# A change to a kernel

A Trainium2 kernel in Tile for eight cores. Each change is traced through the code before it is run; then its result is given, and at the end why.

## The inputs

From the reference program:

~~~python
D_MODEL = 1024
BATCH = 1
SEQ = 512
DEPTH = 1
D_MIX = D_MODEL
D_A = D_MIX // 2
A_GROUPS = 4
A_DH = D_A // A_GROUPS
A_CHUNK = 128
D_B = D_MIX - D_A
B_HEADS = 8
B_DH = D_B // B_HEADS
B_BLOCK = 256
B_TOPK = 3
B_QCHUNK = 64
D_IN_PROJ = 2 * D_A + 3 * D_B
D_PLE = 256
N_GROUPS = 4
EXP_PER_GROUP = 8
N_EXPERTS = N_GROUPS * EXP_PER_GROUP
D_FF_EXP = 256
TOP_K_EXP = 2
MOE_TCHUNK = 2048
EPS = 1e-6
NEG = -1e30
kernel_name = "hymba_gmlp_moba_hiermoe_block"
_drawn_inputs = setup_float32
def setup_float32(seed: int = 0) -> dict:
    key = jax.random.key(0)
    ks = jax.random.split(key, 24)
    f = jnp.float32
    nrm = lambda k, shape, s: jax.random.normal(k, shape, f) * s
    gain = lambda k, shape: 1.0 + 0.05 * jax.random.normal(k, shape, f)
    L = DEPTH
    return {
        "x": jax.random.normal(ks[0], (BATCH, SEQ, D_MODEL), f),
        "p": jax.random.normal(ks[1], (DEPTH, BATCH, SEQ, D_PLE), f),
        "g_mix": gain(ks[2], (L, D_MODEL)),
        "w_in": nrm(ks[3], (L, D_MODEL, D_IN_PROJ), D_MODEL ** -0.5),
        "g_v_a": gain(ks[4], (L, D_A)),
        "w_s": nrm(ks[5], (L, A_GROUPS, A_CHUNK, A_CHUNK), A_CHUNK ** -0.5),
        "b_s": 1.0 + 0.1 * jax.random.normal(ks[6], (L, A_GROUPS, A_CHUNK), f),
        "g_q": gain(ks[7], (L, B_DH)),
        "g_k": gain(ks[8], (L, B_DH)),
        "g_out_a": gain(ks[9], (L, D_A)),
        "g_out_b": gain(ks[10], (L, D_B)),
        "w_out": nrm(ks[11], (L, D_MIX, D_MODEL), D_MIX ** -0.5),
        "g_ffn": gain(ks[12], (L, D_MODEL)),
        "w_group": nrm(ks[13], (L, D_MODEL, N_GROUPS), D_MODEL ** -0.5),
        "w_expert": nrm(ks[14], (L, D_MODEL, N_EXPERTS), D_MODEL ** -0.5),
        "w_gate_e": nrm(ks[15], (L, N_EXPERTS, D_MODEL, D_FF_EXP), D_MODEL ** -0.5),
        "w_up_e": nrm(ks[16], (L, N_EXPERTS, D_MODEL, D_FF_EXP), D_MODEL ** -0.5),
        "w_down_e": nrm(ks[17], (L, N_EXPERTS, D_FF_EXP, D_MODEL), D_FF_EXP ** -0.5),
        "g_ple": gain(ks[18], (L, D_MODEL)),
        "w_ple": nrm(ks[19], (L, D_PLE, D_MODEL), D_PLE ** -0.5),
        "w_ple_gate": nrm(ks[20], (L, D_MODEL, D_MODEL), D_MODEL ** -0.5),
    }
def setup_float32(seed=0):
    import zlib
    import numpy as np
    out = dict(_drawn_inputs(seed))
    spreads = {}
    factors = {'g_ple': 8.0}
    for name, (base, spread) in spreads.items():
        noise = np.random.default_rng([zlib.crc32(name.encode()), seed]).standard_normal(out[name].shape)
        drawn = base * np.exp(spread * noise) if base else spread * noise
        out[name] = __import__('jax').numpy.asarray(drawn.astype(out[name].dtype))
    for name, factor in factors.items():
        out[name] = (out[name] * factor).astype(out[name].dtype)
    return out
def setup_inputs():
    return {k: jnp.asarray(v).astype(jnp.bfloat16) for k, v in setup_float32(0).items()}
~~~

## The kernel

This version passes the check below. Lines that stand in the diff are not repeated here, as marked.

~~~python
import concourse.bass as bass
from concourse import mybir
from concourse.masks import make_identity
BF = mybir.dt.bfloat16
F32 = mybir.dt.float32
U32 = mybir.dt.uint32
AF = mybir.ActivationFunctionType
ALU = mybir.AluOpType
AX = mybir.AxisListType.X
ALL = ("core_a", "core_b", "hbm")
GRP = ("core_a", "core_b")
RG = [list(range(8))]
EPS = 1e-6
NEG = -1e30
def input_shard_spec():
    return {
        "p": (None, None, ALL, None),
        "g_v_a": (None, ALL),
        "w_s": (None, GRP, None, None),
        "b_s": (None, GRP, None),
        "w_gate_e": (None, ALL, None, None),
        "w_up_e": (None, ALL, None, None),
        "w_down_e": (None, ALL, None, None),
    }
def kernel(tc, ins, outs):
    nc = tc.nc
# ... lines 27 to 75 stand in the diff
        iota1 = st([128, 128], BF, "iota1")
# ... lines 77 to 133 stand in the diff
        rsv = st([128, 4], F32, "rsv")
        lnv = st([128, 4], F32, "lnv")
        A.activation(lnv[:], ssv[:], AF.Ln, bias=epst[:, 0:1], scale=1.0 / 128)
# ... lines 137 to 305 stand in the diff
        pTs = st([128, 2, 64], BF, "pTs")
        V.tensor_copy(pTs[:].rearrange("p k t -> p (k t)"), tpp[:, 0:128])
        pp = pm("pp")
        for m in range(8):
            for k in range(2):
# ... lines 311 to 321 stand in the diff
        for j in range(3):
# ... lines 323 to 337 stand in the diff
                    mm = hh * 4 + m
                    for j in range(4):
                        T.matmul(g[:, m * 128:(m + 1) * 128], lhsT=hx[:, j, mm * 128:(mm + 1) * 128], rhs=P[:, e, j], start=j == 0, stop=j == 3)
                if hh:
# ... lines 342 to 423 stand in the diff
~~~

## The check

Each version is built for the chip and then run in the instruction-level simulator with its race detector on. The run must end, and the outputs must be finite and agree with the reference within bounds. A version can fail by a data race, a semaphore race, a deadlock, NaN or inf, wrong values, a read of memory that it has not written, or a refusal by the build. The simulator fills memory that was never written with NaN and refuses most reads of bytes that still belong to an earlier tile. Tile gives a tile its slot at its first write; tiles of one tag take their slots in the order in which the code first writes them, while other ready work may be reordered; a deadlock over slots is found when the kernel is built.

## Change 1, to the kernel above

~~~diff
--- before.py
+++ after.py
@@ -27,49 +27,58 @@
     V, A, G, T, S = nc.vector, nc.scalar, nc.gpsimd, nc.tensor, nc.sync
     pid = S.partition_id()
     pidv = V.partition_id()
-    with tc.sbuf_pool(name="sb", bufs=1) as sb, tc.psum_pool(name="ps", bufs=1) as ps:
-        def st(shape, dt, name):
-            return sb.tile(shape, dt, name=name)
+    vhalf = (pidv % 2) * 64
+    eoff = pidv * 4
+    order = tc.manual_schedule(engines={mybir.EngineType.PE, mybir.EngineType.Activation})
+    with tc.sbuf_pool(name="sb", bufs=1) as sb, tc.psum_pool(name="ps", bufs=1) as ps, order:
+        def st(shape, dt, name, tag=None, bufs=1):
+            if tag is None:
+                return sb.tile(shape, dt, name=name)
+            return sb.tile(shape, dt, name=name, tag=tag, bufs=bufs)
         def pt(name):
             return ps.tile([128, 1024], BF, name=name, tag="t", bufs=2)
         def pm(name):
             return ps.tile([128, 512], F32, name=name, tag="m", bufs=6)
-        x_sb = sb.tile([128, 4, 1024], BF, name="x_sb", tag="x8")
+        g_raw = st([8, 128], BF, "g_raw")
+        A.dma_start(out=g_raw[:], in_=ins["g_mix"][0].rearrange("(k p) -> k p", p=128))
+        x_sb = st([128, 4, 1024], BF, "x_sb", "x8")
         xv = ins["x"][0].rearrange("(n p) d -> p n d", p=128)
         for j in range(4):
-            S.dma_start(out=x_sb[:, j], in_=xv[:, j])
-        w = st([128, 8, 6, 64], BF, "w")
+            A.dma_start(out=x_sb[:, j], in_=xv[:, j])
+        w = st([128, 8, 384], BF, "w")
         W = ins["w_in"][0].rearrange("(k p) c -> p k c", p=128)
         own = pid * 64
-        par = (pid + 1 - 2 * (pid % 2)) * 64
-        for i, off in enumerate((own, 512 + own, 512 + par, 1024 + own, 1536 + own, 2048 + own)):
-            S.dma_start(out=w[:, :, i], in_=W[:, :, bass.ds(off, 64)])
-        g_raw = st([40, 128], BF, "g_raw")
-        V.memset(g_raw[:], 0.0)
-        G.dma_start(out=g_raw[0:8], in_=ins["g_mix"][0].rearrange("(k p) -> k p", p=128))
-        G.dma_start(out=g_raw[32:33, 0:64], in_=ins["g_q"][0:1])
-        G.dma_start(out=g_raw[33:34, 0:64], in_=ins["g_k"][0:1])
-        G.dma_start(out=g_raw[34:35], in_=ins["b_s"][0])
-        ws_raw = st([128, 128], BF, "ws_raw")
-        G.dma_start(out=ws_raw[:], in_=ins["w_s"][0, 0])
-        gv_b = st([128, 64], BF, "gv_b")
-        G.dma_start(out=gv_b[:], in_=ins["g_v_a"][0:1].to_broadcast([128, 64]))
-        G.dma_start(out=g_raw[8:16], in_=ins["g_ffn"][0].rearrange("(k p) -> k p", p=128))
-        G.dma_start(out=g_raw[16:24], in_=ins["g_ple"][0].rearrange("(k p) -> k p", p=128))
-        G.dma_start(out=g_raw[24:32, 0:64], in_=ins["g_out_a"][0].rearrange("(k p) -> k p", p=64))
-        G.dma_start(out=g_raw[24:32, 64:128], in_=ins["g_out_b"][0].rearrange("(k p) -> k p", p=64))
+        S.dma_start(out=w[:, :, 0:64], in_=W[:, :, bass.ds(own, 64)])
+        S.dma_start(out=w[:, :, 64:192], in_=W[:, :, bass.ds(512 + (pid // 2) * 128, 128)])
+        for i in range(3):
+            S.dma_start(out=w[:, :, 192 + i * 64:256 + i * 64], in_=W[:, :, bass.ds(1024 + 512 * i + own, 64)])
         idn = st([128, 128], BF, "idn")
         make_identity(nc, idn[:])
+        r_raw = st([32, 128], BF, "r_raw")
+        V.memset(r_raw[:], 0.0)
+        ws_raw = st([128, 128], BF, "ws_raw")
+        gv_b = st([128, 64], BF, "gv_b")
+        G.dma_start(out=r_raw[24:25, 0:64], in_=ins["g_q"][0:1])
+        G.dma_start(out=r_raw[25:26, 0:64], in_=ins["g_k"][0:1])
+        G.dma_start(out=r_raw[26:27], in_=ins["b_s"][0])
+        G.dma_start(out=ws_raw[:], in_=ins["w_s"][0, 0])
+        G.dma_start(out=gv_b[:], in_=ins["g_v_a"][0:1].to_broadcast([128, 64]))
         cmask = st([128, 128], BF, "cmask")
         V.memset(cmask[:], 0.0)
         G.affine_select(out=cmask[:], in_=cmask[:], compare_op=ALU.is_ge, fill=NEG, base=0,
                         pattern=[[-1, 128]], channel_multiplier=1)
+        G.dma_start(out=r_raw[0:8], in_=ins["g_ffn"][0].rearrange("(k p) -> k p", p=128))
+        G.dma_start(out=r_raw[8:16], in_=ins["g_ple"][0].rearrange("(k p) -> k p", p=128))
+        G.dma_start(out=r_raw[16:24, 0:64], in_=ins["g_out_a"][0].rearrange("(k p) -> k p", p=64))
+        G.dma_start(out=r_raw[16:24, 64:128], in_=ins["g_out_b"][0].rearrange("(k p) -> k p", p=64))
+        epst = st([128, 1], F32, "epst")
+        V.memset(epst[:], EPS)
+        ones = st([128, 128], BF, "ones")
+        V.memset(ones[:], 1.0)
         hones = st([128, 128], BF, "hones")
         V.memset(hones[:], 0.0)
         V.memset(hones[0:64, 0:64], 1.0)
         V.memset(hones[64:128, 64:128], 1.0)
-        ones = st([128, 128], BF, "ones")
-        V.memset(ones[:], 1.0)
         ltri = st([128, 128], BF, "ltri")
         G.affine_select(out=ltri[:], in_=ones[:], compare_op=ALU.is_gt, fill=0.0, base=0,
                         pattern=[[1, 128]], channel_multiplier=-1)
@@ -77,57 +86,84 @@
         G.iota(iota1[:], pattern=[[1, 128]], base=1, channel_multiplier=0, allow_small_or_imprecise_dtypes=True)
         iota32 = st([64, 32], F32, "iota32")
         G.iota(iota32[:], pattern=[[1, 32]], base=0, channel_multiplier=0, allow_small_or_imprecise_dtypes=True)
-        epst = st([128, 1], F32, "epst")
-        V.memset(epst[:], EPS)
-        def rsqrt_mean(out, in_, n):
-            tmp = st(list(out.shape), F32, "rs_tmp")
-            A.activation(tmp[:], in_, AF.Ln, bias=epst[0:out.shape[0], 0:1], scale=1.0 / n)
-            A.activation(out, tmp[:], AF.Exp, scale=-0.5)
-        xT = st([128, 8, 512], BF, "xT")
+        xo_raw = st([64, 1024], BF, "xo_raw")
+        S.dma_start(out=xo_raw[:], in_=ins["x"][0, bass.ds(own, 64)])
+        wo = st([128, 8, 1024], BF, "wo")
+        S.dma_start(out=wo[0:64], in_=ins["w_out"][0, 0:512].rearrange("(r p) d -> p r d", p=64))
+        S.dma_start(out=wo[64:128], in_=ins["w_out"][0, 512:1024].rearrange("(r p) d -> p r d", p=64))
+        wr = st([128, 8, 36], BF, "wr")
+        S.dma_start(out=wr[:, :, 0:32], in_=ins["w_expert"][0].rearrange("(k p) e -> p k e", p=128))
+        S.dma_start(out=wr[:, :, 32:36], in_=ins["w_group"][0].rearrange("(k p) e -> p k e", p=128))
+        p_sb = st([64, 256], BF, "p_sb")
+        S.dma_start(out=p_sb[:], in_=ins["p"][0, 0])
+        wp = st([128, 2, 1024], BF, "wp")
+        S.dma_start(out=wp[:], in_=ins["w_ple"][0].rearrange("(k p) d -> p k d", p=128))
+        wg = st([128, 4, 8, 256], BF, "wg")
+        wu = st([128, 4, 8, 256], BF, "wu")
+        wd = st([128, 4, 2, 1024], BF, "wd")
+        for e in range(4):
+            S.dma_start(out=wg[:, e], in_=ins["w_gate_e"][0, e].rearrange("(k p) f -> p k f", p=128))
+            S.dma_start(out=wu[:, e], in_=ins["w_up_e"][0, e].rearrange("(k p) f -> p k f", p=128))
+            S.dma_start(out=wd[:, e], in_=ins["w_down_e"][0, e].rearrange("(k p) f -> p k f", p=128))
+        wpg = st([128, 8, 1024], BF, "wpg")
+        for h in range(2):
+            S.dma_start(out=wpg[:, 4 * h:4 * h + 4], in_=ins["w_ple_gate"][0, 512 * h:512 * h + 512].rearrange("(k p) d -> p k d", p=128))
+        A.preload_act_table_set("natural_log_exp_and_others")
+        t = pt("gt")
+        T.transpose(t[:, 0:8], g_raw[:], idn[0:8, 0:8])
+        gmx = st([128, 8], F32, "gmx")
+        V.tensor_copy(gmx[:], t[:, 0:8])
+        xT = st([128, 8, 512], BF, "xT", "xT8")
         junk = st([128, 1024], BF, "junk")
         ssx = st([128, 4], F32, "ssx")
-        A.preload_act_table_set("natural_log_exp_and_others")
         for j in range(4):
             t = pt("xt")
             for k in range(8):
                 T.transpose(t[:, k * 128:(k + 1) * 128], x_sb[:, j, k * 128:(k + 1) * 128], idn[:])
-            V.tensor_copy(xT[:, :, j * 128:(j + 1) * 128], t[:].rearrange("p (k q) -> p k q", k=8))
+            V.tensor_tensor(xT[:, :, j * 128:(j + 1) * 128], t[:].rearrange("p (k q) -> p k q", k=8),
+                            gmx[:].unsqueeze(2).to_broadcast([128, 8, 128]), op=ALU.mult)
             A.activation(junk[:], x_sb[:, j], AF.Square, accum_out=ssx[:, j:j + 1])
         rsx = st([128, 4], F32, "rsx")
-        rsqrt_mean(rsx[:], ssx[:], 1024)
-        t = pt("gt")
-        T.transpose(t[:, 0:40], g_raw[:], idn[0:40, 0:40])
-        gT = st([128, 40], F32, "gT")
-        V.tensor_copy(gT[:], t[:, 0:40])
+        lnx = st([128, 4], F32, "lnx")
+        A.activation(lnx[:], ssx[:], AF.Ln, bias=epst[:, 0:1], scale=1.0 / 1024)
+        A.activation(rsx[:], lnx[:], AF.Exp, scale=-0.5)
+        A.preload_act_table(AF.Gelu_apprx_tanh)
+        ga = st([128, 4, 192], BF, "ga")
+        qkv = st([128, 4, 3, 64], BF, "qkv")
+        for i in range(4):
+            a = pm("pa")
+            for k in range(8):
+                T.matmul(a[:, 0:192], lhsT=xT[:, k, i * 128:(i + 1) * 128], rhs=w[:, k, 0:192], start=k == 0, stop=k == 7)
+            A.activation(ga[:, i], a[:, 0:192], AF.Gelu_apprx_tanh, scale=rsx[:, i:i + 1])
+        A.preload_act_table_set("natural_log_exp_and_others")
+        ssqk = st([128, 4, 2], F32, "ssqk")
+        for i in range(4):
+            a = pm("pb")
+            for k in range(8):
+                T.matmul(a[:, 0:192], lhsT=xT[:, k, i * 128:(i + 1) * 128], rhs=w[:, k, 192:384], start=k == 0, stop=k == 7)
+            for q in range(2):
+                A.activation(junk[:, 0:64], a[:, 64 * q:64 * q + 64], AF.Square, scale=rsx[:, i:i + 1], accum_out=ssqk[:, i, q:q + 1])
+            V.tensor_scalar(qkv[:, i].rearrange("p a b -> p (a b)"), a[:, 0:192], rsx[:, i:i + 1], None, op0=ALU.mult)
+        lnq = st([128, 8], F32, "lnq")
+        rsqk = st([128, 4, 2], F32, "rsqk")
+        A.activation(lnq[:], ssqk[:].rearrange("p i a -> p (i a)"), AF.Ln, bias=epst[:, 0:1], scale=1.0 / 64)
+        A.activation(rsqk[:].rearrange("p i a -> p (i a)"), lnq[:], AF.Exp, scale=-0.5)
+        qn = st([128, 4, 2, 64], BF, "qn")
+        V.tensor_tensor(qn[:], qkv[:, :, 0:2], rsqk[:].unsqueeze(3).to_broadcast([128, 4, 2, 64]), op=ALU.mult)
+        t = pt("gt2")
+        T.transpose(t[:, 0:32], r_raw[:], idn[0:32, 0:32])
+        gT = st([128, 32], F32, "gT")
+        V.tensor_copy(gT[:], t[:, 0:32])
         gqk = st([64, 1], F32, "gqk")
-        V.scalar_tensor_tensor(out=gqk[:], in0=gT[0:64, 32:33], scalar=0.125, in1=gT[0:64, 33:34], op0=ALU.mult, op1=ALU.mult)
+        V.scalar_tensor_tensor(out=gqk[:], in0=gT[0:64, 24:25], scalar=0.125, in1=gT[0:64, 25:26], op0=ALU.mult, op1=ALU.mult)
         wst = st([128, 128], BF, "wst")
         G.affine_select(out=ws_raw[:], in_=ws_raw[:], compare_op=ALU.is_ge, fill=0.0, base=0,
                         pattern=[[-1, 128]], channel_multiplier=1)
         t = pt("wt")
         T.transpose(t[:, 0:128], ws_raw[:], idn[:])
         V.tensor_copy(wst[:], t[:, 0:128])
-        xo = st([128, 8, 64], BF, "xo")
-        V.tensor_copy(xo[:], xT[:, :, bass.ds(pidv * 64, 64)])
-        for g in range(2):
-            for k in range(8):
-                V.tensor_scalar(w[:, k, 3 * g:3 * g + 3], w[:, k, 3 * g:3 * g + 3], gT[:, k:k + 1], None, op0=ALU.mult)
-        ga = st([128, 4, 3, 64], BF, "ga")
-        qkv = st([128, 4, 3, 64], BF, "qkv")
-        for i in range(4):
-            a = pm("pa")
-            for k in range(8):
-                T.matmul(a[:, 0:192], lhsT=xT[:, k, i * 128:(i + 1) * 128], rhs=w[:, k, 0:3].rearrange("p a b -> p (a b)"), start=k == 0, stop=k == 7)
-            A.activation(ga[:, i].rearrange("p a b -> p (a b)"), a[:, 0:192], AF.Gelu_apprx_tanh, scale=rsx[:, i:i + 1])
-        A.preload_act_table_set("natural_log_exp_and_others")
-        for i in range(4):
-            a = pm("pb")
-            for k in range(8):
-                T.matmul(a[:, 0:192], lhsT=xT[:, k, i * 128:(i + 1) * 128], rhs=w[:, k, 3:6].rearrange("p a b -> p (a b)"), start=k == 0, stop=k == 7)
-            V.tensor_scalar(qkv[:, i].rearrange("p a b -> p (a b)"), a[:, 0:192], rsx[:, i:i + 1], None, op0=ALU.mult)
-        ycat = st([128, 4, 2, 64], BF, "ycat")
+        gav = ga[:, :, 64:192]
         sqv = st([128, 4, 128], BF, "sqv")
-        gav = ga[:, :, 1:3].rearrange("p i a b -> p i (a b)")
         V.tensor_tensor(sqv[:], gav, gav, op=ALU.mult)
         ssv = st([128, 4], F32, "ssv")
         V.reduce_sum(ssv[:], sqv[:], axis=AX)
@@ -137,169 +173,85 @@
         A.activation(rsv[:], lnv[:], AF.Exp, scale=-0.5)
         vn = st([128, 4, 64], BF, "vn")
         for i in range(4):
-            V.scalar_tensor_tensor(out=vn[:, i], in0=ga[:, i, 1], scalar=rsv[:, i:i + 1], in1=gv_b[:], op0=ALU.mult, op1=ALU.mult)
-        mx = pm("mx")
-        T.matmul(mx[:, 0:256], lhsT=wst[:], rhs=vn[:].rearrange("p i b -> p (i b)"), start=True, stop=True)
-        V.scalar_tensor_tensor(out=ycat[:, :, 0], in0=mx[:, 0:256].rearrange("p (i b) -> p i b", i=4), scalar=gT[:, 34:35], in1=ga[:, :, 0], op0=ALU.add, op1=ALU.mult)
-        sqk = st([128, 4, 2, 64], BF, "sqk")
-        V.tensor_tensor(sqk[:], qkv[:, :, 0:2], qkv[:, :, 0:2], op=ALU.mult)
-        ssqk = st([128, 8], F32, "ssqk")
-        V.reduce_sum(ssqk[:], sqk[:].rearrange("p i a b -> p (i a) b"), axis=AX)
-        lnq = st([128, 8], F32, "lnq")
-        rsqk = st([128, 4, 2], F32, "rsqk")
-        A.activation(lnq[:], ssqk[:], AF.Ln, bias=epst[:, 0:1], scale=1.0 / 64)
-        A.activation(rsqk[:].rearrange("p i a -> p (i a)"), lnq[:], AF.Exp, scale=-0.5)
-        qn = st([128, 4, 2, 64], BF, "qn")
-        V.tensor_tensor(qn[:], qkv[:, :, 0:2], rsqk[:].unsqueeze(3).to_broadcast([128, 4, 2, 64]), op=ALU.mult)
+            V.scalar_tensor_tensor(out=vn[:, i], in0=ga[:, i, bass.ds(64 + vhalf, 64)], scalar=rsv[:, i:i + 1], in1=gv_b[:], op0=ALU.mult, op1=ALU.mult)
         tq = pt("tq")
-        for i in range(4):
-            for a in range(2):
+        for a in range(2):
+            for i in range(4):
                 T.transpose(tq[0:64, a * 512 + i * 128:a * 512 + (i + 1) * 128], qn[:, i, a], idn[:])
         qkT = st([64, 2, 512], BF, "qkT")
+        V.tensor_scalar(qkT[:, 0], tq[0:64, 0:512], gqk[:, 0:1], None, op0=ALU.mult)
         A.activation(qkT[:, 1], tq[0:64, 512:1024], AF.Copy)
-        V.tensor_scalar(qkT[:, 0], tq[0:64, 0:512], gqk[:, 0:1], None, op0=ALU.mult)
         nmx = st([128, 4], F32, "nmx")
         rsum = st([128, 4], F32, "rsum")
         rinv = st([128, 4], F32, "rinv")
+        sc = {}
+        pr = {}
         for i in (3, 2, 1, 0):
             n = (i + 1) * 128
-            s = pm("sc")
+            s = sc[i] = pm("sc")
             T.matmul(s[:, 0:n], lhsT=qkT[:, 0, i * 128:n], rhs=qkT[:, 1, 0:n], start=True, stop=False)
             T.matmul(s[:, i * 128:n], lhsT=idn[:], rhs=cmask[:], start=False, stop=True)
             V.tensor_reduce(nmx[:, i:i + 1], s[:, 0:n], axis=AX, op=ALU.max, negate=True)
-            pr = sb.tile([128, 512], BF, name="pr", tag="pr", bufs=2)
-            A.activation(pr[:, 0:n], s[:, 0:n], AF.Exp, bias=nmx[:, i:i + 1], accum_out=rsum[:, i:i + 1])
-            tp = pt("tp")
+            pr[i] = st([128, n], BF, "pr%d" % i)
+            A.activation(pr[i][:], s[:, 0:n], AF.Exp, bias=nmx[:, i:i + 1], accum_out=rsum[:, i:i + 1])
+            V.reciprocal(rinv[:, i:i + 1], rsum[:, i:i + 1])
+            V.tensor_scalar(pr[i][:], pr[i][:], rinv[:, i:i + 1], None, op0=ALU.mult)
+        mx = pm("mx")
+        T.matmul(mx[:, 0:256], lhsT=wst[:], rhs=vn[:].rearrange("p i b -> p (i b)"), start=True, stop=True)
+        ya = st([128, 4, 64], BF, "ya")
+        V.scalar_tensor_tensor(out=ya[:], in0=mx[:, 0:256].rearrange("p (i b) -> p i b", i=4), scalar=gT[:, 26:27], in1=ga[:, :, 0:64], op0=ALU.add, op1=ALU.mult)
+        yT = st([128, 512], BF, "yT")
+        o = pm("o")
+        prT = st([128, 4, 512], BF, "prT")
+        def pv(i):
             for b in range(i + 1):
-                T.transpose(tp[:, b * 128:(b + 1) * 128], pr[:, b * 128:(b + 1) * 128], idn[:])
-            prT = sb.tile([128, 512], BF, name="prT", tag="prT", bufs=2)
-            V.tensor_copy(prT[:, 0:n], tp[:, 0:n])
-            o = pm("o")
+                T.matmul(o[64:128, i * 128:(i + 1) * 128], lhsT=qkv[:, b, 2], rhs=prT[:, i, b * 128:(b + 1) * 128], start=b == 0, stop=b == i)
+        tp = pt("tp")
+        for i in (3, 2):
             for b in range(i + 1):
-                T.matmul(o[:, 0:64], lhsT=prT[:, b * 128:(b + 1) * 128], rhs=qkv[:, b, 2], start=b == 0, stop=b == i)
-            V.reciprocal(rinv[:, i:i + 1], rsum[:, i:i + 1])
-            V.tensor_scalar(ycat[:, i, 1], o[:, 0:64], rinv[:, i:i + 1], None, op0=ALU.mult)
+                T.transpose(tp[:, (3 - i) * 512 + b * 128:(3 - i) * 512 + (b + 1) * 128], pr[i][:, b * 128:(b + 1) * 128], idn[:])
+            n = (i + 1) * 128
+            if i == 3:
+                V.tensor_copy(prT[:, i, 0:n], tp[:, 0:n])
+            else:
+                A.activation(prT[:, i, 0:n], tp[:, 512:512 + n], AF.Copy)
         ty = pt("ty")
         for i in range(4):
-            T.transpose(ty[:, i * 128:(i + 1) * 128], ycat[:, i].rearrange("p a b -> p (a b)"), idn[:])
-        yT = st([128, 512], BF, "yT")
-        V.tensor_copy(yT[:], ty[:, 0:512])
+            T.transpose(ty[0:64, i * 128:(i + 1) * 128], ya[:, i], idn[:])
+        A.activation(yT[0:64], ty[0:64, 0:512], AF.Copy)
+        pv(3)
+        tp = pt("tp1")
+        for i in (1, 0):
+            for b in range(i + 1):
+                T.transpose(tp[:, (1 - i) * 256 + b * 128:(1 - i) * 256 + (b + 1) * 128], pr[i][:, b * 128:(b + 1) * 128], idn[:])
+        V.tensor_copy(prT[:, 1, 0:256], tp[:, 0:256])
+        V.tensor_copy(prT[:, 0, 0:128], tp[:, 256:384])
+        pv(2)
+        pv(1)
+        pv(0)
+        V.tensor_copy(yT[64:128], o[64:128])
         yr = st([128, 8, 64], BF, "yr")
         with tc.collective(replica_groups=RG, shared_outs=[yr[:]], sems=1) as cc:
             (rv,) = cc.sems
             inc = cc.remote_dma_broadcast_einops(yr[:], yT[:], remote_sem=rv, rearrange="R p (S t) -> S p R t")
             cc.wait_inc(rv, inc, acquire=[yr[:]])
-        wo = st([128, 8, 1024], BF, "wo")
-        S.dma_start(out=wo[0:64], in_=ins["w_out"][0, 0:512].rearrange("(r p) d -> p r d", p=64))
-        S.dma_start(out=wo[64:128], in_=ins["w_out"][0, 512:1024].rearrange("(r p) d -> p r d", p=64))
-        wr = st([128, 8, 36], BF, "wr")
-        S.dma_start(out=wr[:, :, 0:32], in_=ins["w_expert"][0].rearrange("(k p) e -> p k e", p=128))
-        S.dma_start(out=wr[:, :, 32:36], in_=ins["w_group"][0].rearrange("(k p) e -> p k e", p=128))
-        wg = st([128, 4, 8, 256], BF, "wg")
-        wu = st([128, 4, 8, 256], BF, "wu")
-        wd = st([128, 4, 2, 1024], BF, "wd")
-        for e in range(4):
-            S.dma_start(out=wg[:, e], in_=ins["w_gate_e"][0, e].rearrange("(k p) f -> p k f", p=128))
-            S.dma_start(out=wu[:, e], in_=ins["w_up_e"][0, e].rearrange("(k p) f -> p k f", p=128))
-            S.dma_start(out=wd[:, e], in_=ins["w_down_e"][0, e].rearrange("(k p) f -> p k f", p=128))
-        p_sb = st([64, 256], BF, "p_sb")
-        S.dma_start(out=p_sb[:], in_=ins["p"][0, 0])
-        wp = st([128, 2, 1024], BF, "wp")
-        S.dma_start(out=wp[:], in_=ins["w_ple"][0].rearrange("(k p) d -> p k d", p=128))
-        wpg = st([128, 8, 1024], BF, "wpg")
-        for h in range(2):
-            S.dma_start(out=wpg[:, 4 * h:4 * h + 4], in_=ins["w_ple_gate"][0, 512 * h:512 * h + 512].rearrange("(k p) d -> p k d", p=128))
-        def colsum_rsqrt(sq, lhs, n, name):
-            s = pm("cs")
-            for k in range(8):
-                T.matmul(s[:, 0:64], lhsT=lhs[:], rhs=sq[:, k], start=k == 0, stop=k == 7)
+        def bk(g):
+            return g.unsqueeze(2).to_broadcast([128, 8, 64])
+        def bt(r):
+            return r.unsqueeze(1).to_broadcast([128, 8, 64])
+        def colsum_rsqrt(s, n, name):
             ln = st([128, 64], F32, name + "l")
             rs = st([128, 64], F32, name + "r")
             A.activation(ln[:], s[:, 0:64], AF.Ln, bias=epst[:, 0:1], scale=1.0 / n)
             A.activation(rs[:], ln[:], AF.Exp, scale=-0.5)
             return rs
-        def bk(g):
-            return g.unsqueeze(2).to_broadcast([128, 8, 64])
-        def bt(r):
-            return r.unsqueeze(1).to_broadcast([128, 8, 64])
-        ysq = st([128, 8, 64], BF, "ysq")
-        V.tensor_tensor(ysq[:], yr[:], yr[:], op=ALU.mult)
-        rsy = colsum_rsqrt(ysq, hones, 512, "rsy")
-        yg = st([128, 8, 64], F32, "yg")
-        V.tensor_tensor(yg[:], yr[:], bk(gT[:, 24:32]), op=ALU.mult)
-        yn = st([128, 8, 64], BF, "yn")
-        V.tensor_tensor(yn[:], yg[:], bt(rsy[:]), op=ALU.mult)
-        ph = pm("ph")
-        for m in range(8):
-            for r in range(8):
-                T.matmul(ph[:, m * 64:(m + 1) * 64], lhsT=wo[:, r, m * 128:(m + 1) * 128], rhs=yn[:, r], start=r == 0, stop=r == 7)
-        h = st([128, 8, 64], F32, "h")
-        V.tensor_tensor(h[:], ph[:].rearrange("p (m t) -> p m t", m=8), xo[:], op=ALU.add)
-        hsq = st([128, 8, 64], BF, "hsq")
-        A.activation(hsq[:], h[:], AF.Square)
-        rsh = colsum_rsqrt(hsq, ones, 1024, "rsh")
-        hg = st([128, 8, 64], F32, "hg")
-        V.tensor_tensor(hg[:], h[:], bk(gT[:, 8:16]), op=ALU.mult)
-        hn = st([128, 8, 64], BF, "hn")
-        V.tensor_tensor(hn[:], hg[:], bt(rsh[:]), op=ALU.mult)
-        th = pt("th")
+        t = pt("xot")
         for k in range(8):
-            T.transpose(th[0:64, k * 128:(k + 1) * 128], hn[:, k], idn[:])
-        snd = st([64, 1024], BF, "snd")
-        V.tensor_copy(snd[:], th[0:64])
-        hx = st([128, 4, 1024], BF, "hx")
-        with tc.collective(replica_groups=RG, shared_outs=[hx[:]], sems=1) as cc:
-            (rv,) = cc.sems
-            inc = cc.remote_dma_broadcast_einops(hx[:], snd[:], remote_sem=rv, repeat="R (j p) f -> S (R p) j f", sizes={"j": 4})
-            cc.wait_inc(rv, inc, acquire=[hx[:]])
-        pl = pm("pl")
-        for k in range(8):
-            T.matmul(pl[0:64, 0:36], lhsT=hn[:, k], rhs=wr[:, k], start=k == 0, stop=k == 7)
-        lg = st([64, 40], F32, "lg")
-        V.memset(lg[:], NEG)
-        V.tensor_copy(lg[:, 0:36], pl[0:64, 0:36])
-        gm = st([64, 8], F32, "gm")
-        gi = st([64, 8], U32, "gi")
-        V.max(gm[:], lg[:, 32:40])
-        V.max_index(gi[:], gm[:], lg[:, 32:40])
-        ngm = st([64, 1], F32, "ngm")
-        V.tensor_scalar(ngm[:], gm[:, 0:1], -1.0, None, op0=ALU.mult)
-        gex = st([64, 4], F32, "gex")
-        gsum = st([64, 1], F32, "gsum")
-        A.activation(gex[:], lg[:, 32:36], AF.Exp, bias=ngm[:, 0:1], accum_out=gsum[:])
-        gif = st([64, 1], F32, "gif")
-        V.tensor_copy(gif[:], gi[:, 0:1])
-        pen = st([64, 4], F32, "pen")
-        V.tensor_scalar(pen[:], iota32[:, 0:4], gif[:, 0:1], NEG, op0=ALU.not_equal, op1=ALU.mult)
-        em = st([64, 4, 8], F32, "em")
-        V.tensor_tensor(em[:], lg[:, 0:32].rearrange("p (g e) -> p g e", g=4), pen[:].unsqueeze(2).to_broadcast([64, 4, 8]), op=ALU.add)
-        e8 = st([64, 8], F32, "e8")
-        ei = st([64, 8], U32, "ei")
-        emf = em[:].rearrange("p g e -> p (g e)")
-        V.max(e8[:], emf)
-        V.max_index(ei[:], e8[:], emf)
-        eif = st([64, 2], F32, "eif")
-        V.tensor_copy(eif[:], ei[:, 0:2])
-        dl = st([64, 1], F32, "dl")
-        V.tensor_tensor(dl[:], e8[:, 1:2], e8[:, 0:1], op=ALU.subtract)
-        ex = st([64, 1], F32, "ex")
-        A.activation(ex[:], dl[:], AF.Exp)
-        den = st([64, 1], F32, "den")
-        V.scalar_tensor_tensor(out=den[:], in0=ex[:], scalar=1.0, in1=gsum[:], op0=ALU.add, op1=ALU.mult)
-        cw = st([64, 2], F32, "cw")
-        V.reciprocal(cw[:, 0:1], den[:])
-        V.tensor_tensor(cw[:, 1:2], cw[:, 0:1], ex[:], op=ALU.mult)
-        c1 = st([64, 32], F32, "c1")
-        c2 = st([64, 32], F32, "c2")
-        cmb = st([64, 32], BF, "cmb")
-        V.tensor_scalar(c1[:], iota32[:], eif[:, 0:1], cw[:, 0:1], op0=ALU.is_equal, op1=ALU.mult)
-        V.tensor_scalar(c2[:], iota32[:], eif[:, 1:2], cw[:, 1:2], op0=ALU.is_equal, op1=ALU.mult)
-        V.tensor_tensor(cmb[:], c1[:], c2[:], op=ALU.add)
-        cx = st([128, 4, 32], BF, "cx")
-        with tc.collective(replica_groups=RG, shared_outs=[cx[:]], sems=1) as cc:
-            (rv,) = cc.sems
-            inc = cc.remote_dma_broadcast_einops(cx[:], cmb[:], remote_sem=rv, repeat="R (j p) f -> S (R p) j f", sizes={"j": 4})
-            cc.wait_inc(rv, inc, acquire=[cx[:]])
+            T.transpose(t[:, k * 64:(k + 1) * 64], xo_raw[:, k * 128:(k + 1) * 128], idn[0:64, 0:64])
+        xo = st([128, 8, 64], BF, "xo")
+        V.tensor_copy(xo[:].rearrange("p k t -> p (k t)"), t[:, 0:512])
+        for r in range(8):
+            V.tensor_scalar(wo[:, r], wo[:, r], gT[:, 16 + r:17 + r], None, op0=ALU.mult)
         tpp = pt("tpp")
         for k in range(2):
             T.transpose(tpp[:, k * 64:(k + 1) * 64], p_sb[:, k * 128:(k + 1) * 128], idn[0:64, 0:64])
@@ -311,11 +263,102 @@
                 T.matmul(pp[:, m * 64:(m + 1) * 64], lhsT=wp[:, k, m * 128:(m + 1) * 128], rhs=pTs[:, k], start=k == 0, stop=k == 1)
         ple = st([128, 8, 64], BF, "ple")
         A.activation(ple[:].rearrange("p m t -> p (m t)"), pp[:], AF.Copy)
+        wrf = st([128, 8, 36], F32, "wrf")
+        V.tensor_copy(wrf[:], wr[:])
+        ysq = st([128, 8, 64], BF, "ysq", "sq")
+        V.tensor_tensor(ysq[:], yr[:], yr[:], op=ALU.mult)
+        s = pm("cs")
+        for k in range(8):
+            T.matmul(s[:, 0:64], lhsT=hones[:], rhs=ysq[:, k], start=k == 0, stop=k == 7)
+        rsy = colsum_rsqrt(s, 512, "rsy")
+        yn = st([128, 8, 64], BF, "yn")
+        V.tensor_tensor(yn[:], yr[:], bt(rsy[:]), op=ALU.mult)
+        ph = pm("ph")
+        for m in range(8):
+            for r in range(8):
+                T.matmul(ph[:, m * 64:(m + 1) * 64], lhsT=wo[:, r, m * 128:(m + 1) * 128], rhs=yn[:, r], start=r == 0, stop=r == 7)
+        h = st([128, 8, 64], F32, "h")
+        V.tensor_tensor(h[:], ph[:].rearrange("p (m t) -> p m t", m=8), xo[:], op=ALU.add)
+        hg = st([128, 8, 64], BF, "hg")
+        V.tensor_tensor(hg[:], h[:], bk(gT[:, 0:8]), op=ALU.mult)
+        hsq = st([128, 8, 64], BF, "hsq", "sq")
+        A.activation(hsq[:], h[:], AF.Square)
+        th = pt("th")
+        for k in range(8):
+            T.transpose(th[0:64, k * 128:(k + 1) * 128], hg[:, k], idn[:])
+        snd = st([64, 1024], BF, "snd")
+        V.tensor_copy(snd[:], th[0:64])
+        hx = st([128, 4, 1024], BF, "hx")
+        with tc.collective(replica_groups=RG, shared_outs=[hx[:]], sems=1) as cc:
+            (rv,) = cc.sems
+            inc = cc.remote_dma_broadcast_einops(hx[:], snd[:], remote_sem=rv, repeat="R (j p) f -> S (R p) j f", sizes={"j": 4})
+            cc.wait_inc(rv, inc, acquire=[hx[:]])
+        hgf = st([128, 8, 64], F32, "hgf")
+        V.tensor_tensor(hgf[:], h[:], bk(gT[:, 0:8]), op=ALU.mult)
+        ph2 = pm("hs")
+        for k in range(8):
+            T.matmul(ph2[0:64, 0:1], lhsT=hsq[:, k], rhs=ones[:, 0:1], start=k == 0, stop=k == 7)
+        lnh = st([64, 1], F32, "lnh")
+        rsh = st([64, 1], F32, "rsh")
+        A.activation(lnh[:], ph2[0:64, 0:1], AF.Ln, bias=epst[0:64, 0:1], scale=1.0 / 1024)
+        A.activation(rsh[:], lnh[:], AF.Exp, scale=-0.5)
+        pl = pm("pl")
+        for k in range(8):
+            T.matmul(pl[0:64, 0:36], lhsT=hgf[:, k], rhs=wrf[:, k], start=k == 0, stop=k == 7)
+        lg = st([64, 40], F32, "lg")
+        V.memset(lg[:], NEG)
+        V.tensor_scalar(lg[:, 0:36], pl[0:64, 0:36], rsh[:, 0:1], None, op0=ALU.mult)
+        gm = st([64, 8], F32, "gm")
+        gi = st([64, 8], U32, "gi")
+        V.max(gm[:], lg[:, 32:40])
+        ngm = st([64, 1], F32, "ngm")
+        V.tensor_scalar(ngm[:], gm[:, 0:1], -1.0, None, op0=ALU.mult)
+        gex = st([64, 4], F32, "gex")
+        gsum = st([64, 1], F32, "gsum")
+        A.activation(gex[:], lg[:, 32:36], AF.Exp, bias=ngm[:, 0:1], accum_out=gsum[:])
+        V.max_index(gi[:], gm[:], lg[:, 32:40])
+        gif = st([64, 1], F32, "gif")
+        V.tensor_copy(gif[:], gi[:, 0:1])
+        pen = st([64, 4], F32, "pen")
+        V.tensor_scalar(pen[:], iota32[:, 0:4], gif[:, 0:1], NEG, op0=ALU.not_equal, op1=ALU.mult)
+        em = st([64, 4, 8], F32, "em")
+        V.tensor_tensor(em[:], lg[:, 0:32].rearrange("p (g e) -> p g e", g=4), pen[:].unsqueeze(2).to_broadcast([64, 4, 8]), op=ALU.add)
+        e8 = st([64, 8], F32, "e8")
+        ei = st([64, 8], U32, "ei")
+        emf = em[:].rearrange("p g e -> p (g e)")
+        V.max(e8[:], emf)
+        dl = st([64, 1], F32, "dl")
+        V.tensor_tensor(dl[:], e8[:, 1:2], e8[:, 0:1], op=ALU.subtract)
+        ex = st([64, 1], F32, "ex")
+        A.activation(ex[:], dl[:], AF.Exp)
         A.preload_act_table(AF.Silu)
-        co = st([128, 4, 4], BF, "co")
-        V.tensor_copy(co[:], cx[:, :, bass.ds(pidv * 4, 4)])
+        V.max_index(ei[:], e8[:], emf)
+        eif = st([64, 2], F32, "eif")
+        V.tensor_copy(eif[:], ei[:, 0:2])
+        den = st([64, 1], F32, "den")
+        V.scalar_tensor_tensor(out=den[:], in0=ex[:], scalar=1.0, in1=gsum[:], op0=ALU.add, op1=ALU.mult)
+        cw = st([64, 2], F32, "cw")
+        V.reciprocal(cw[:, 0:1], den[:])
+        V.tensor_tensor(cw[:, 1:2], cw[:, 0:1], ex[:], op=ALU.mult)
+        c1 = st([64, 32], F32, "c1")
+        c2 = st([64, 32], F32, "c2")
+        cmb = st([64, 33], BF, "cmb")
+        V.tensor_copy(cmb[:, 32:33], rsh[:])
+        V.tensor_scalar(c1[:], iota32[:], eif[:, 0:1], cw[:, 0:1], op0=ALU.is_equal, op1=ALU.mult)
+        V.tensor_scalar(c2[:], iota32[:], eif[:, 1:2], cw[:, 1:2], op0=ALU.is_equal, op1=ALU.mult)
+        V.tensor_tensor(cmb[:, 0:32], c1[:], c2[:], op=ALU.add)
+        cx = st([128, 4, 33], BF, "cx")
+        with tc.collective(replica_groups=RG, shared_outs=[cx[:]], sems=1) as cc:
+            (rv,) = cc.sems
+            inc = cc.remote_dma_broadcast_einops(cx[:], cmb[:], remote_sem=rv, repeat="R (j p) f -> S (R p) j f", sizes={"j": 4})
+            cc.wait_inc(rv, inc, acquire=[cx[:]])
+        macc = st([128, 8, 512], BF, "macc", "xT8")
+        G.memset(macc[:], 0.0)
+        co = st([128, 4, 5], F32, "co")
+        V.tensor_copy(co[:, :, 0:4], cx[:, :, bass.ds(eoff, 4)])
+        V.tensor_copy(co[:, :, 4:5], cx[:, :, 32:33])
         mk = st([128, 4, 4], BF, "mk")
-        V.tensor_scalar(mk[:], co[:], 0.0, None, op0=ALU.is_gt)
+        V.tensor_scalar(mk[:], co[:, :, 0:4], 0.0, None, op0=ALU.is_gt)
         pk = pm("pk")
         pkv = pk[:, 0:16].rearrange("p (j e) -> p j e", j=4)
         T.matmul(pk[:, 0:16], lhsT=ltri[:], rhs=mk[:].rearrange("p j e -> p (j e)"), start=True, stop=False)
@@ -323,15 +366,19 @@
             T.matmul(pkv[:, j + 1:4], lhsT=ones[:], rhs=mk[:, j:j + 1].to_broadcast([128, 3 - j, 4]), start=False, stop=j == 2)
         rk = st([128, 16], F32, "rk")
         V.scalar_tensor_tensor(out=rk[:], in0=pk[:, 0:16], scalar=1.0, in1=mk[:].rearrange("p j e -> p (j e)"), op0=ALU.add, op1=ALU.mult)
+        pn = pm("pn")
+        for j in range(4):
+            T.matmul(pn[:, 0:4], lhsT=ones[:], rhs=mk[:, j], start=j == 0, stop=j == 3)
         P = st([128, 4, 4, 128], BF, "P")
-        for e in range(4):
+        Q = st([128, 4, 4, 128], BF, "Q")
+        def onehots(e):
             for j in range(4):
-                V.tensor_scalar(P[:, e, j], iota1[:], rk[:, j * 4 + e:j * 4 + e + 1], None, op0=ALU.is_equal)
-        Sc = st([128, 4, 512], BF, "Sc")
-        cs = st([128, 4], F32, "cs")
-        ye = st([128, 4, 1024], BF, "ye")
-        for e in range(4):
-            xe = sb.tile([128, 8, 128], BF, name="xe", tag="xe", bufs=2)
+                V.tensor_scalar(P[:, e, j], iota1[:], rk[:, j * 4 + e:j * 4 + e + 1], co[:, j, 4:5], op0=ALU.is_equal, op1=ALU.mult)
+        def onehots_c(e):
+            for j in range(4):
+                V.tensor_scalar(Q[:, e, j], iota1[:], rk[:, j * 4 + e:j * 4 + e + 1], co[:, j, e:e + 1], op0=ALU.is_equal, op1=ALU.mult)
+        def gather(e):
+            xe = st([128, 8, 128], BF, "xe", "xe", 2)
             for hh in range(2):
                 g = pm("g")
                 for m in range(4):
@@ -342,82 +389,115 @@
                     A.activation(xe[:, 4:8].rearrange("p m s -> p (m s)"), g[:], AF.Copy)
                 else:
                     V.tensor_copy(xe[:, 0:4].rearrange("p m s -> p (m s)"), g[:])
-            pc = pm("pc")
-            for j in range(4):
-                T.matmul(pc[:, 0:1], lhsT=P[:, e, j], rhs=co[:, j, e:e + 1], start=j == 0, stop=j == 3)
-            V.tensor_copy(cs[:, e:e + 1], pc[:, 0:1])
+            return xe
+        def scat(e, out):
             tsc = pt("tsc")
             for j in range(4):
-                T.transpose(tsc[:, j * 128:(j + 1) * 128], P[:, e, j], idn[:])
-            V.tensor_copy(Sc[:, e].rearrange("p (R j q) -> p j R q", R=8, j=4), tsc[:, 0:512].rearrange("p (j R q) -> p j R q", j=4, R=8))
+                T.transpose(tsc[:, j * 128:(j + 1) * 128], Q[:, e, j], idn[:])
+            V.tensor_copy(out.rearrange("p (R j q) -> p j R q", R=8, j=4), tsc[:, 0:512].rearrange("p (j R q) -> p j R q", j=4, R=8))
+        def gate_up(e, xe):
             gu = pm("gu")
             for m, wt in enumerate((wg, wg, wu, wu)):
                 f = (m % 2) * 128
                 for k in range(8):
                     T.matmul(gu[:, m * 128:(m + 1) * 128], lhsT=wt[:, e, k, f:f + 128], rhs=xe[:, k], start=k == 0, stop=k == 7)
-            sl = sb.tile([128, 256], BF, name="sl", tag="sl", bufs=2)
+            sl = st([128, 256], BF, "sl", "sl", 2)
             A.activation(sl[:], gu[:, 0:256], AF.Silu)
-            aT = sb.tile([128, 2, 128], BF, name="aT", tag="aT", bufs=2)
+            aT = st([128, 2, 128], BF, "aT", "aT", 2)
             V.tensor_tensor(aT[:].rearrange("p f s -> p (f s)"), gu[:, 256:512], sl[:], op=ALU.mult)
+            return aT
+        def down(e, aT, out):
             for hh in range(2):
                 d = pm("d")
                 for f in range(2):
                     T.matmul(d[:], lhsT=aT[:, f], rhs=wd[:, e, f, hh * 512:(hh + 1) * 512], start=f == 0, stop=f == 1)
                 if hh:
-                    A.activation(ye[:, e, 512:1024], d[:], AF.Copy, scale=cs[:, e:e + 1])
+                    A.activation(out[:, 512:1024], d[:], AF.Copy)
                 else:
-                    V.tensor_scalar(ye[:, e, 0:512], d[:], cs[:, e:e + 1], None, op0=ALU.mult)
+                    V.tensor_copy(out[:, 0:512], d[:])
+        Sc = st([128, 4, 512], BF, "Sc")
+        ye = st([128, 4, 1024], BF, "ye")
+        xe, aT = {}, {}
+        onehots(0)
+        onehots(1)
+        xe[0] = gather(0)
+        onehots_c(0)
+        onehots(2)
+        xe[1] = gather(1)
+        scat(0, Sc[:, 0])
+        onehots_c(1)
+        onehots(3)
+        aT[0] = gate_up(0, xe[0])
+        xe[2] = gather(2)
+        scat(1, Sc[:, 1])
+        onehots_c(2)
+        aT[1] = gate_up(1, xe[1])
+        down(0, aT[0], ye[:, 0])
+        xe[3] = gather(3)
+        scat(2, Sc[:, 2])
+        onehots_c(3)
+        aT[2] = gate_up(2, xe[2])
+        down(1, aT[1], ye[:, 1])
+        scat(3, Sc[:, 3])
+        aT[3] = gate_up(3, xe[3])
+        down(2, aT[2], ye[:, 2])
+        down(3, aT[3], ye[:, 3])
         A.preload_act_table_set("natural_log_exp_and_others")
         rec = st([128, 2, 8, 256], BF, "rec")
-        h2 = st([128, 8, 64], F32, "h2")
         for hh in range(2):
-            mo = sb.tile([128, 8, 4, 64], BF, name="mo", tag="mo", bufs=2)
+            mo = st([128, 8, 4, 64], BF, "mo", "mo", 2)
             for m in range(4):
                 mm = hh * 4 + m
                 q = pm("q")
                 for e in range(4):
                     T.matmul(q[:], lhsT=ye[:, e, mm * 128:(mm + 1) * 128], rhs=Sc[:, e], start=e == 0, stop=e == 3)
-                qv = q[:].rearrange("p (S t) -> p S t", S=8)
-                if m % 2:
-                    A.activation(mo[:, :, m], qv, AF.Copy)
-                else:
-                    V.tensor_copy(mo[:, :, m], qv)
+                V.tensor_tensor(mo[:, :, m], q[:].rearrange("p (S t) -> p S t", S=8), macc[:, mm].rearrange("p (S t) -> p S t", S=8), op=ALU.add)
             with tc.collective(replica_groups=RG, shared_outs=[rec[:, hh]], sems=1) as cc:
                 (rv,) = cc.sems
                 inc = cc.remote_dma_broadcast_einops(rec[:, hh], mo[:].rearrange("p S m t -> p S (m t)"), remote_sem=rv, rearrange="R p S f -> S p R f")
                 cc.wait_inc(rv, inc, acquire=[rec[:, hh]])
+        h2 = st([128, 8, 64], F32, "h2")
+        qsq = st([128, 8, 64], BF, "qsq", "sq")
+        hp = st([128, 8, 64], BF, "hp")
+        s = pm("cs")
+        pg = [pm("pga"), pm("pgb")]
+        for hh in range(2):
+            m4 = slice(4 * hh, 4 * hh + 4)
             pr2 = pm("pr2")
             for r in range(8):
                 T.matmul(pr2[:, 0:256], lhsT=idn[:], rhs=rec[:, hh, r], start=r == 0, stop=r == 7)
-            V.tensor_tensor(h2[:, 4 * hh:4 * hh + 4].rearrange("p m t -> p (m t)"), pr2[:, 0:256], h[:, 4 * hh:4 * hh + 4].rearrange("p m t -> p (m t)"), op=ALU.add)
-        qsq = st([128, 8, 64], BF, "qsq")
-        A.activation(qsq[:], h2[:], AF.Square)
-        hp = st([128, 8, 64], BF, "hp")
-        V.tensor_tensor(hp[:], h2[:], bk(gT[:, 16:24]), op=ALU.mult)
-        rsp = colsum_rsqrt(qsq, ones, 1024, "rsp")
-        pg = pm("pg")
-        for m in range(8):
-            for k in range(8):
-                T.matmul(pg[:, m * 64:(m + 1) * 64], lhsT=wpg[:, k, m * 128:(m + 1) * 128], rhs=hp[:, k], start=k == 0, stop=k == 7)
+            V.tensor_tensor(h2[:, m4], pr2[:, 0:256].rearrange("p (m t) -> p m t", m=4), h[:, m4], op=ALU.add)
+            A.activation(qsq[:, m4], h2[:, m4], AF.Square)
+            V.tensor_tensor(hp[:, m4], h2[:, m4], gT[:, 8 + 4 * hh:12 + 4 * hh].unsqueeze(2).to_broadcast([128, 4, 64]), op=ALU.mult)
+            for k in range(4 * hh, 4 * hh + 4):
+                T.matmul(s[:, 0:64], lhsT=ones[:], rhs=qsq[:, k], start=k == 0, stop=k == 7)
+            for m in range(8):
+                for k in range(4 * hh, 4 * hh + 4):
+                    T.matmul(pg[hh][:, m * 64:(m + 1) * 64], lhsT=wpg[:, k, m * 128:(m + 1) * 128], rhs=hp[:, k], start=k % 4 == 0, stop=k % 4 == 3)
+        rsp = colsum_rsqrt(s, 1024, "rsp")
         A.preload_act_table(AF.Sigmoid)
+        zl = st([128, 8, 64], F32, "zl")
+        V.tensor_copy(zl[:].rearrange("p m t -> p (m t)"), pg[0][:])
         z = st([128, 8, 64], F32, "z")
-        V.tensor_tensor(z[:], pg[:].rearrange("p (m t) -> p m t", m=8), bt(rsp[:]), op=ALU.mult)
         sg = st([128, 8, 64], BF, "sg")
-        A.activation(sg[:], z[:], AF.Sigmoid)
-        pv = st([128, 8, 64], F32, "pv")
-        V.tensor_tensor(pv[:], sg[:], ple[:], op=ALU.mult)
         oT = st([128, 8, 64], BF, "oT")
-        V.tensor_tensor(oT[:], pv[:], h2[:], op=ALU.add)
+        fin = st([64, 1024], BF, "fin")
+        fx = [st([128, 4, 512], BF, "fx%d" % i, "fx%d" % i) for i in range(2)]
         to = pt("to")
-        for m in range(8):
-            T.transpose(to[0:64, m * 128:(m + 1) * 128], oT[:, m], idn[:])
-        fin = st([64, 1024], BF, "fin")
-        V.tensor_copy(fin[:], to[0:64])
-        fx = sb.tile([128, 4, 1024], BF, name="fx", tag="x8")
-        with tc.collective(replica_groups=RG, shared_outs=[fx[:]], sems=1) as cc:
-            (rv,) = cc.sems
-            inc = cc.remote_dma_broadcast_einops(fx[:], fin[:], remote_sem=rv, repeat="R (j p) f -> S (R p) j f", sizes={"j": 4})
-            cc.wait_inc(rv, inc, acquire=[fx[:]])
-        ov = outs[0][0].rearrange("(R j q) d -> R q j d", R=8, j=4)
-        for r in range(8):
-            (S if r % 2 else A).dma_start(out=ov[r], in_=fx[r * 16:(r + 1) * 16])
+        ov = outs[0][0].rearrange("(P j) d -> P j d", j=4)
+        for hh in range(2):
+            m4 = slice(4 * hh, 4 * hh + 4)
+            rb = rsp[:].unsqueeze(1).to_broadcast([128, 4, 64])
+            V.tensor_tensor(z[:, m4], pg[1][:, 256 * hh:256 * hh + 256].rearrange("p (m t) -> p m t", m=4), zl[:, m4], op=ALU.add)
+            V.tensor_tensor(z[:, m4], z[:, m4], rb, op=ALU.mult)
+            A.activation(sg[:, m4], z[:, m4], AF.Sigmoid)
+            V.tensor_tensor(sg[:, m4], sg[:, m4], ple[:, m4], op=ALU.mult)
+            V.tensor_tensor(oT[:, m4].rearrange("p m (j q) -> p m q j", j=4), sg[:, m4].rearrange("p m (q j) -> p m q j", j=4), h2[:, m4].rearrange("p m (q j) -> p m q j", j=4), op=ALU.add)
+            for m in range(4 * hh, 4 * hh + 4):
+                T.transpose(to[0:64, m * 128:(m + 1) * 128], oT[:, m], idn[:])
+            V.tensor_copy(fin[:, 512 * hh:512 * hh + 512], to[0:64, 512 * hh:512 * hh + 512])
+            with tc.collective(replica_groups=RG, shared_outs=[fx[hh][:]], sems=1) as cc:
+                (rv,) = cc.sems
+                inc = cc.remote_dma_broadcast_einops(fx[hh][:], fin[:, 512 * hh:512 * hh + 512], remote_sem=rv, repeat="R (j p) f -> S (R p) j f", sizes={"j": 4})
+                cc.wait_inc(rv, inc, acquire=[fx[hh][:]])
+            S.dma_start(out=ov[:, :, 512 * hh:512 * hh + 512], in_=fx[hh][:])
~~~

### Trace

1. Hunks in order.
 - Setup: `vhalf`, `eoff`, and a manual order for PE and Activation. `st` gains tag and bufs. `g_raw` shrinks to 8 rows, and `r_raw` takes 32 rows. `w` becomes [128, 8, 384].
 - Weights load early, and `xo_raw` is new. `g_mix` moves from `w` to `xT`, and `xT` takes tag `xT8`.
 - Attention: `pr` is normalised before its transpose, and `o` is built transposed on partitions 64:128.
 - FFN: `hg` is sent unnormalised. The router runs in fp32, and `rsh` travels in column 32 of `cmb`/`cx`. `macc` shares `xT8`.
 - Experts: `P` carries rsh, `Q` carries the combine weight, and the loop is software-pipelined. `pn` is new.
 - Tail: two `rec` collectives precede both reductions. `pga`/`pgb` split K. `fx0`/`fx1` replace the shared `x8` tile, and the output order is permuted.

2. Do the `w` columns match their readers? The DMA `bass.ds(512 + (pid // 2) * 128, 128)` fills 64:192 with the pair's v columns.
 - For pid 0, own v is columns 64:128 of `ga`, and vhalf = 0. For pid 3, the pair starts at 640 and own v is 512+192 = 704, an offset of 64, so vhalf = 64. For pid 7, 896 and 960 again differ by 64.
 - `ga[:, i, bass.ds(64 + vhalf, 64)]` therefore reads own v. The mean square over 64:192 covers the whole group of 128.
 - q, k and v start at 1024 + 512*i + own. For i = 2 and pid 7 the end is 2048+448+64 = 2560, exactly D_IN_PROJ.

3. Do the gain rows match? ffn is 0:8, ple 8:16, out 16:24, g_q 24, g_k 25, b_s 26. The readers use `gT[:, 0:8]`, `8 + 4 * hh`, `16 + r`, 24:25, 25:26 and 26:27. Rows 27:32 and the short halves are cleared by `V.memset(r_raw[:], 0.0)` before the transpose. Every byte is written.

4. `xT` multiplies the PSUM transpose by `gmx` from SBUF, which is one PSUM input. `ssx` is taken from raw `x_sb`, so the norm is unchanged. In the pb loop ACT and DVE read the same bank; Tile orders same-bank pairs of engines.

5. Attention indices. For i = 3, `tp` 0:512 goes to `prT[:, 3]`. For i = 2, 512:896 is read as `tp[:, 512:512 + n]` with n = 384. For i = 1 the range is 0:256, and for i = 0 it is 256:384; both copies match.
 - `pv(3)` writes o[64:128, 384:512] with start at b = 0. `pv(2)` then clears the bits of the bank's upper quadrants, but group 3 is already closed and its data stays, as the Trainium skill's PSUM page states for `first_mm`.
 - Rows 0:64 of `yT` come from `ty` and rows 64:128 from `o`. All 128 rows are written before the send.

6. Can the fixed PE and ACT orders lock? The t tag has 2 slots and m has 6, which is 8 banks.
 - gt, then xt four times: each slot is freed by a DVE instruction. tp, ty, tp1: `tp1` needs `tp` freed by the DVE copy and by the ACT copy of i = 2, which ACT issues before its copy of `ty`.
 - `o` is declared before `prT` but first written at `pv(3)`, after `mx`.
 - Experts: xe has 2 slots. `gather(2)` follows `gate_up(0)`, and `gather(3)` follows `gate_up(1)`. aT: `gate_up(2)` follows `down(0)`, and `gate_up(3)` follows `down(1)`. ACT has the same sequence, so no edge points backwards.
 - In the tail, first writes are pr2, cs, pga, pr2, pgb: five tiles in six slots.

7. Shared tags. `macc` is written by `G.memset` after the last `xT` reader, the pb matmuls. `ysq`, `hsq` and `qsq` rotate in one slot: ysq's last reader is the hones sum, hsq's is `ph2`, and both precede the next write on PE or ACT. `macc` is cleared in full before the `q` addition reads it.

8. Router. `hgf` and `wrf` are both fp32. `ph2` gives [64, 1] per token, and the scalar of `lg` is `rsh[:, 0:1]` on partitions 0:64. `cmb` has column 32 from `rsh` and 0:32 from `c1 + c2`, so all 33 are written. `co` is fp32 with column 4 = rsh; both pointer scalars of `P` and `Q` are fp32, so they have the same dtype, as the DVE needs.

9. Expert arithmetic. `P` is one-hot times rsh, so hx·P is the normalised token. `Q` transposed carries the combine weight, so `ye` needs no scale. Ranks stop at 128 per expert, the same capacity as before; the mean load is 512*2/32 = 32. `pn` is written and never read, which costs one slot until its last matmul.

10. Tail accumulation. `cs` opens at k = 0 in hh = 0 and closes at k = 7 in hh = 1. Between these, only the banks of pga, pr2 and pgb receive a start. For `pg[hh]`, each m column group opens at k % 4 == 0 and closes at 3 before the next m. `zl` copies pga, and `z` adds pgb from PSUM to SBUF, one PSUM input.

11. Output order. `oT` column j*16+q takes token q*4+j. The collective puts row (j p) at partition R*16+p, slot j, which is token R*64+4p+j. `ov` maps (P j) to 4P+j, and P = R*16+p gives the same number. The three free dims match those already used by `qn`.

12. Is there space? Large tiles per partition:
 - inputs and weights: x_sb 8192, w 6144, wo/wg/wu/wd/wpg 81920, wp 4096, xo_raw 2048;
 - xT8 8192, prT 4096, hx 8192, P and Q 8192, xe 4096, Sc 4096;
 - ye 8192, rec 8192, mo 8192, fx 8192.

 With the remaining tiles the sum is about 218,000 bytes, plus about 2 KiB of small ones, so near 220,000. The physical 224 KiB is 229,376. The Trainium skill's SBUF page gives about 208 KiB (212,992) once the DMA-descriptor scratch is taken, which this sum exceeds. The printed lines do not show how much this build reserves or whether slots of finished tags are reused. This is an open risk of a refusal.

13. Weighing. Indices, orders, accumulation groups and shared slots all close. No race, hang or wrong value follows from the printed lines. The remaining doubt is space: over the 208 KiB figure, under the physical size. If it fails, the build would refuse it first. The riskiest new access is the reuse of `xT8` by `macc`, closed by the pb matmuls being the last readers of `xT`. The forecast is a pass, with a real chance of a refusal for space.

Verdict before the run: it passes the check (chance of passing: 60 in 100).

### Result

The version was refused by the build.

~~~text
ValueError: Not enough space for pool "sb" with 214.875 kb per partition, max_allocated=0 in MemoryType.SB. There was 207.8740234375 kb per partition left
Pool allocated at kernel.py:38
~~~

## Trying a fix

Step 12 found it: pool "sb" asks 214.875 kb against 207.874 left, so at least 7.001 kb must go. `hx` matches `x_sb` in shape and first lands long after its last readers; tag `x8` frees 8 kb and leaves `fx0`/`fx1` split.

~~~diff
--- before.py
+++ after.py
@@ -289,5 +289,5 @@
         snd = st([64, 1024], BF, "snd")
         V.tensor_copy(snd[:], th[0:64])
-        hx = st([128, 4, 1024], BF, "hx")
+        hx = st([128, 4, 1024], BF, "hx", "x8")
         with tc.collective(replica_groups=RG, shared_outs=[hx[:]], sems=1) as cc:
             (rv,) = cc.sems
~~~

The pool falls to 206.875 kb, about 1 kb under the limit. The remote writes into `hx` now depend on the release of `x_sb`, whose transposes and Square activations end before attention; the earlier kernel shared `x8` with its received `fx` in the same way. No cycle over the slot is visible. The remaining risk is a second fault that the refusal hid, in the collectives, the fixed orders or the numbers. Chance of passing: 80 in 100.

The patched version passed the check.

The run confirms that one tag on `hx` makes the pool fit and that no second fault was hidden, in the check and not on a chip. The patch cures the fault. It gives up next to nothing: writes into `hx` must now wait until `x_sb` is released, long before. Putting `fx0` and `fx1` back into one tile under `x8` should free as much.

## Why change 1 failed

The rule comes from the refusal and from `tc.sbuf_pool(name="sb", bufs=1)`, a pool that stays open for the whole kernel: in such a pool, without `offset=`, a tile with its own name or tag keeps its own slot for the whole kernel, and tiles share one only through a common tag or name.

The passing kernel protected these lines with `fx = sb.tile([128, 4, 1024], BF, name="fx", tag="x8")`, which put the output tile in the slot of the input. The change took it off that tag while adding tiles such as `Q`, `wrf`, `hgf`, `zl` and `xo_raw`.

On a chip. The build refuses this version, so no program exists and nothing reaches a chip.

The trace in hindsight. Step 12 reached the right total and step 13 then set it aside. Its "near 220,000" is within 32 bytes of the reported size (220,032), and its 212,992 is 129 bytes above the 212,863 left. With the sum some 7 kb over the Trainium skill's usable SBUF size, the step still set "The physical 224 KiB is 229,376" beside it and added "The printed lines do not show how much this build reserves or whether slots of finished tags are reused".

The first is true but is not the limit: the step itself quotes the skill's figure after scratch and sees it exceeded, yet step 13 counts "under the physical size" in favour of a pass. The second overlooked that the printed code gives most tiles a name of their own and shares slots by explicit tags; reuse such as `"xT8"` would be pointless if slots of finished tags were reused anyway.

The itemised tiles add to only 172,032 bytes, so about 48,000 were taken in a lump, though the total proved sound. Step 1 noted that "`fx0`/`fx1` replace the shared `x8` tile" and step 12 counted `x_sb` and `fx` apart, but no step drew from this that the output tiles alone add 8192 bytes to the passing kernel's pool. Step 13 should have forecast the refusal.

The pass of the patched version bears out the verdict of step 13 on everything but space, within the check. Step 10 also lists `pgb` among the banks that receive a start before `cs` closes; its first start comes after the `cs` matmul with k = 7, which does no harm here.

To carry over. When a change adds tiles to a nearly full `bufs=1` pool or takes a tile off a shared tag, sum the slots of every distinct tag or name (two where a tile asks for `bufs` of 2) and compare with the usable SBUF after the DMA scratch, not the physical size. A sum above that usable figure is a refusal, not an open risk.
